# Reordering of the first four FFN activation units across PE, ScalarE and VectorE: up products, transposes and transposed-activation evacuation

A Trainium2 kernel in raw Bass, reviewed for correctness before it was run.

## The reference

~~~python
import math
import jax, jax.numpy as jnp
from jax import lax
import numpy as np
D_MODEL = 1024
BATCH = 1
SEQ = 256
DEPTH = 2
POOL_WINDOWS = (2, 4, 8, 16)
N_POOL_GROUPS = 4
POOL_GROUP_DIM = 64
POOL_WIDTH = N_POOL_GROUPS * POOL_GROUP_DIM
DIFF_HEADS = 6
DIFF_HEAD_DIM = 64
DIFF_V_DIM = 2 * DIFF_HEAD_DIM
DIFF_QK = 2 * DIFF_HEADS * DIFF_HEAD_DIM
DIFF_WIDTH = DIFF_HEADS * DIFF_V_DIM
DIFF_QBLOCK = 128
CONV_CH = 256
CONV_WIDTH = 31
MOBA_HEADS = 6
MOBA_HEAD_DIM = 128
MOBA_WIDTH = MOBA_HEADS * MOBA_HEAD_DIM
MOBA_BLOCK = 256
MOBA_TOPK = 3
MOBA_QCHUNK = 16
MIX_WIDTH = POOL_WIDTH + DIFF_WIDTH
AB_IN = POOL_WIDTH + 2 * DIFF_QK + DIFF_WIDTH
CD_IN = 2 * CONV_CH + 3 * MOBA_WIDTH
D_FF = -(-8 * D_MODEL // (3 * 256)) * 256
N_AB = (DEPTH + 1) // 2
N_CD = DEPTH // 2
EPS = 1e-6
NEG = -1e30
kernel_name = "hybrid_pool_diffattn_conformer_moba_trunk"
def rms_norm(x, g):
    x32 = x.astype(jnp.float32)
    y = x32 * lax.rsqrt(jnp.mean(jnp.square(x32), axis=-1, keepdims=True) + EPS)
    return (y * g).astype(x.dtype)
def layer_norm(x, g, b):
    x32 = x.astype(jnp.float32)
    mu = jnp.mean(x32, axis=-1, keepdims=True)
    var = jnp.mean(jnp.square(x32 - mu), axis=-1, keepdims=True)
    return ((x32 - mu) * lax.rsqrt(var + EPS) * g + b).astype(x.dtype)
def multiscale_pool(u, w_groups, scale):
    B_, S, _ = u.shape
    u32 = u.astype(jnp.float32)
    cs = jnp.cumsum(u32, axis=1)
    cs = jnp.concatenate([jnp.zeros_like(cs[:, :1]), cs], axis=1)
    pos = jnp.arange(S)
    outs = []
    for g, w in enumerate(POOL_WINDOWS):
        sl = slice(g * POOL_GROUP_DIM, (g + 1) * POOL_GROUP_DIM)
        c = cs[:, :, sl]
        upper = c[:, 1:]
        lower = jnp.pad(c, ((0, 0), (w - 1, 0), (0, 0)))[:, :S]
        cnt = jnp.minimum(pos + 1, w).astype(jnp.float32)[None, :, None]
        outs.append((upper - lower) / cnt - u32[:, :, sl])
    d = jnp.stack(outs, axis=2).astype(u.dtype)
    y = jnp.einsum('bsgc,gcd->bsgd', d, w_groups)
    return y.reshape(B_, S, POOL_WIDTH) * scale
def diff_attention(q, k, v, lam_params, subln_g, lam_init):
    B_, S = q.shape[:2]
    lp = lam_params.astype(jnp.float32)
    lam = jnp.exp(jnp.sum(lp[0] * lp[1])) - jnp.exp(jnp.sum(lp[2] * lp[3])) + lam_init
    kh = k.transpose(0, 2, 1, 3)
    vh = v.transpose(0, 2, 1, 3)
    nblk = S // DIFF_QBLOCK
    qb = q.reshape(B_, nblk, DIFF_QBLOCK, 2 * DIFF_HEADS, DIFF_HEAD_DIM).transpose(1, 0, 3, 2, 4)
    key_pos = jnp.arange(S)
    scale = DIFF_HEAD_DIM ** -0.5
    def block(args):
        q_blk, bi = args
        s = jnp.einsum('bhqd,bhkd->bhqk', q_blk, kh).astype(jnp.float32) * scale
        q_pos = bi * DIFF_QBLOCK + jnp.arange(DIFF_QBLOCK)
        s = jnp.where(key_pos[None, :] <= q_pos[:, None], s, NEG)
        p = jax.nn.softmax(s, axis=-1).reshape(B_, DIFF_HEADS, 2, DIFF_QBLOCK, S)
        a = p[:, :, 0] - lam * p[:, :, 1]
        return jnp.einsum('bhqk,bhkd->bhqd', a.astype(vh.dtype), vh)
    o = lax.map(block, (qb, jnp.arange(nblk)))
    o = rms_norm(o, subln_g) * (1.0 - lam_init)
    return o.transpose(1, 0, 3, 2, 4).reshape(B_, S, DIFF_WIDTH)
def conformer_conv(u, conv_w, conv_b, ln_g, ln_b):
    h = u[..., :CONV_CH] * jax.nn.sigmoid(u[..., CONV_CH:])
    h = lax.conv_general_dilated(
        h, conv_w[:, None, :], window_strides=(1,), padding=[(CONV_WIDTH - 1, 0)],
        dimension_numbers=('NWC', 'WIO', 'NWC'), feature_group_count=CONV_CH) + conv_b
    return jax.nn.silu(layer_norm(h, ln_g, ln_b))
def moba_attention(q, k, v):
    B_, S = q.shape[:2]
    Sp = -(-S // MOBA_BLOCK) * MOBA_BLOCK
    pad = ((0, 0), (0, Sp - S), (0, 0), (0, 0))
    q, k, v = [jnp.pad(t, pad).transpose(0, 2, 1, 3) for t in (q, k, v)]
    nb = Sp // MOBA_BLOCK
    topk = min(MOBA_TOPK, nb)
    k_blocks = k.reshape(B_, MOBA_HEADS, nb, MOBA_BLOCK, MOBA_HEAD_DIM)
    v_blocks = v.reshape(B_, MOBA_HEADS, nb, MOBA_BLOCK, MOBA_HEAD_DIM)
    k_mean = jnp.mean(k_blocks.astype(jnp.float32), axis=3).astype(k.dtype)
    nch = Sp // MOBA_QCHUNK
    qc = q.reshape(B_, MOBA_HEADS, nch, MOBA_QCHUNK, MOBA_HEAD_DIM).transpose(2, 0, 1, 3, 4)
    b_idx = jnp.arange(B_)[:, None, None, None]
    h_idx = jnp.arange(MOBA_HEADS)[None, :, None, None]
    blk_ids = jnp.arange(nb)
    own_off = jnp.arange(MOBA_BLOCK)
    scale = MOBA_HEAD_DIM ** -0.5
    def chunk(args):
        q_c, ci = args
        start = ci * MOBA_QCHUNK
        i = start // MOBA_BLOCK
        q_pos = start + jnp.arange(MOBA_QCHUNK)
        gate = jnp.einsum('bhqd,bhnd->bhqn', q_c, k_mean).astype(jnp.float32)
        gate = jnp.where(blk_ids < i, gate, NEG)
        _, idx = lax.top_k(gate, topk)
        valid = idx < i
        k_sel = k_blocks[b_idx, h_idx, idx]
        v_sel = v_blocks[b_idx, h_idx, idx]
        s_sel = jnp.einsum('bhqd,bhqjkd->bhqjk', q_c, k_sel).astype(jnp.float32) * scale
        s_sel = jnp.where(valid[..., None], s_sel, NEG).reshape(B_, MOBA_HEADS, MOBA_QCHUNK, topk * MOBA_BLOCK)
        k_own = lax.dynamic_slice_in_dim(k, i * MOBA_BLOCK, MOBA_BLOCK, axis=2)
        v_own = lax.dynamic_slice_in_dim(v, i * MOBA_BLOCK, MOBA_BLOCK, axis=2)
        s_own = jnp.einsum('bhqd,bhkd->bhqk', q_c, k_own).astype(jnp.float32) * scale
        s_own = jnp.where(i * MOBA_BLOCK + own_off[None, :] <= q_pos[:, None], s_own, NEG)
        p = jax.nn.softmax(jnp.concatenate([s_sel, s_own], axis=-1), axis=-1)
        p_sel = p[..., :topk * MOBA_BLOCK].reshape(B_, MOBA_HEADS, MOBA_QCHUNK, topk, MOBA_BLOCK).astype(v.dtype)
        p_own = p[..., topk * MOBA_BLOCK:].astype(v.dtype)
        return (jnp.einsum('bhqjk,bhqjkd->bhqd', p_sel, v_sel)
                + jnp.einsum('bhqk,bhkd->bhqd', p_own, v_own))
    o = lax.map(chunk, (qc, jnp.arange(nch)))
    return o.transpose(1, 0, 3, 2, 4).reshape(B_, Sp, MOBA_WIDTH)[:, :S]
def setup_inputs(seed: int = 0) -> dict:
    key = jax.random.key(seed)
    ks = jax.random.split(key, 20)
    f32 = jnp.float32
    def nrm(k, shape, s):
        return jax.random.normal(k, shape, f32) * s
    return {
        "x": nrm(ks[0], (BATCH, SEQ, D_MODEL), 1.0),
        "norm_mix_g": 1.0 + nrm(ks[1], (DEPTH, D_MODEL), 0.02),
        "norm_ffn_g": 1.0 + nrm(ks[2], (DEPTH, D_MODEL), 0.02),
        "norm_final_g": 1.0 + nrm(ks[3], (D_MODEL,), 0.02),
        "ab_w_in": nrm(ks[4], (N_AB, D_MODEL, AB_IN), D_MODEL ** -0.5),
        "ab_w_out": nrm(ks[5], (N_AB, MIX_WIDTH, D_MODEL), MIX_WIDTH ** -0.5),
        "pool_w": nrm(ks[6], (N_AB, N_POOL_GROUPS, POOL_GROUP_DIM, POOL_GROUP_DIM), POOL_GROUP_DIM ** -0.5),
        "pool_scale": 1.0 + nrm(ks[7], (N_AB, POOL_WIDTH), 0.02),
        "diff_lambda": nrm(ks[8], (N_AB, 4, DIFF_HEAD_DIM), 0.1),
        "diff_subln_g": 1.0 + nrm(ks[9], (N_AB, DIFF_V_DIM), 0.02),
        "cd_w_in": nrm(ks[10], (N_CD, D_MODEL, CD_IN), D_MODEL ** -0.5),
        "cd_w_out": nrm(ks[11], (N_CD, MIX_WIDTH, D_MODEL), MIX_WIDTH ** -0.5),
        "conv_w": nrm(ks[12], (N_CD, CONV_WIDTH, CONV_CH), CONV_WIDTH ** -0.5),
        "conv_b": nrm(ks[13], (N_CD, CONV_CH), 0.02),
        "conv_ln_g": 1.0 + nrm(ks[14], (N_CD, CONV_CH), 0.02),
        "conv_ln_b": nrm(ks[15], (N_CD, CONV_CH), 0.02),
        "ffn_w_gate": nrm(ks[16], (DEPTH, D_MODEL, D_FF), D_MODEL ** -0.5),
        "ffn_w_up": nrm(ks[17], (DEPTH, D_MODEL, D_FF), D_MODEL ** -0.5),
        "ffn_w_down": nrm(ks[18], (DEPTH, D_FF, D_MODEL), D_FF ** -0.5),
    }
def reference(x, norm_mix_g, norm_ffn_g, norm_final_g, ab_w_in, ab_w_out, pool_w, pool_scale,
              diff_lambda, diff_subln_g, cd_w_in, cd_w_out, conv_w, conv_b, conv_ln_g, conv_ln_b,
              ffn_w_gate, ffn_w_up, ffn_w_down):
    B_, S, _ = x.shape
    h = x
    for layer in range(DEPTH):
        xn = rms_norm(h, norm_mix_g[layer])
        j = layer // 2
        if layer % 2 == 0:
            proj = xn @ ab_w_in[j]
            o = POOL_WIDTH
            u_pool = proj[..., :o]
            q = proj[..., o:o + DIFF_QK].reshape(B_, S, 2 * DIFF_HEADS, DIFF_HEAD_DIM)
            k = proj[..., o + DIFF_QK:o + 2 * DIFF_QK].reshape(B_, S, 2 * DIFF_HEADS, DIFF_HEAD_DIM)
            v = proj[..., o + 2 * DIFF_QK:].reshape(B_, S, DIFF_HEADS, DIFF_V_DIM)
            lam_init = 0.8 - 0.6 * math.exp(-0.3 * layer)
            y_a = multiscale_pool(u_pool, pool_w[j], pool_scale[j])
            y_b = diff_attention(q, k, v, diff_lambda[j], diff_subln_g[j], lam_init)
            mix = jnp.concatenate([y_a, y_b], axis=-1) @ ab_w_out[j]
        else:
            proj = xn @ cd_w_in[j]
            o = 2 * CONV_CH
            u_conv = proj[..., :o]
            q = proj[..., o:o + MOBA_WIDTH].reshape(B_, S, MOBA_HEADS, MOBA_HEAD_DIM)
            k = proj[..., o + MOBA_WIDTH:o + 2 * MOBA_WIDTH].reshape(B_, S, MOBA_HEADS, MOBA_HEAD_DIM)
            v = proj[..., o + 2 * MOBA_WIDTH:].reshape(B_, S, MOBA_HEADS, MOBA_HEAD_DIM)
            y_c = conformer_conv(u_conv, conv_w[j], conv_b[j], conv_ln_g[j], conv_ln_b[j])
            y_d = moba_attention(q, k, v)
            mix = jnp.concatenate([y_c, y_d], axis=-1) @ cd_w_out[j]
        h = h + mix
        hn = rms_norm(h, norm_ffn_g[layer])
        h = h + (jax.nn.silu(hn @ ffn_w_gate[layer]) * (hn @ ffn_w_up[layer])) @ ffn_w_down[layer]
    return rms_norm(h, norm_final_g)
_drawn_inputs = setup_inputs
def setup_inputs(seed=0):
    import zlib
    import numpy as np
    out = dict(_drawn_inputs(seed))
    spreads = {}
    factors = {'norm_ffn_g': 3.253,
     'norm_final_g': 3.013,
     'pool_scale': 7.182,
     'diff_subln_g': 3.933,
     'conv_b': 5.781,
     'conv_ln_g': 8.0,
     'conv_ln_b': 8.0}
    for name, (base, spread) in spreads.items():
        noise = np.random.default_rng([zlib.crc32(name.encode()), seed]).standard_normal(out[name].shape)
        drawn = base * np.exp(spread * noise) if base else spread * noise
        out[name] = __import__('jax').numpy.asarray(drawn.astype(out[name].dtype))
    for name, factor in factors.items():
        out[name] = (out[name] * factor).astype(out[name].dtype)
    return out
~~~

## The kernel before

This version passed the check below.

Parts that the change does not touch are left out, as marked.

~~~python
import math
from contextlib import ExitStack
import concourse.bass as bass
from concourse import mybir
F32 = mybir.dt.float32
F32R = mybir.dt.float32r
BF16 = mybir.dt.bfloat16
ALU = mybir.AluOpType
ACT = mybir.ActivationFunctionType
AX_X = mybir.AxisListType.X
P = 128
HALVES = 2
EPS = 1e-6
NEG = -1e30
POOL_WINDOWS = (2, 4, 8, 16)
LAM_INIT = 0.8 - 0.6 * math.exp(-0.3 * 0)
IDENT_MADE = 3
MASK_MADE = IDENT_MADE + 3
CONSTS_MADE = MASK_MADE + 1 + sum(1 + (w - 1) for w in POOL_WINDOWS)
CONV_SWISHED = 5
SLAB = 2048
PARTED = 4
FIRST_SLABS = 2
FIRST_PARTS = 3
RAW_SLOTS = 3
SLOTS = 6
LOADS = 2
OUT_ROWS = ((2, 0, 4, 6), (2, 4, 6, 0))
NAT = (4, 5)
NCH = 11
SEVEN_AT = ((4, 8), (4, 8))
SPARE = RAW_SLOTS
EARLY = SPARE + 1
# ... lines 34 to 37 left out
def places():
# ... lines 39 to 55 left out
    for l in range(2):
# ... lines 57 to 64 left out
        for i in range(NCH):
# ... lines 66 to 88 left out
            if i - 1 not in SEVEN_AT[l]:
                for n in range(2):
                    slab(("up", l, i, n))
                if i:
                    slab(("down", l, before(l, i)))
# ... lines 94 to 96 left out
QK_BANKS = ((0, 1), (4, 5), (4, 5))
QK_PAIR_BANKS = (4, 5)
Q_FIRST = (0, 3)
R_BANK = 2
SCORE_BANKS = ((0, 1, 2), (0, 1, 2), (6, 4, 5))
PROB_T_BANKS = ((6, 7), (6, 2), (6, 4))
POOL_BANK = 1
OUT_BANK = (3, 7, 5)
Y_BANK = ((3, 7, 6), (3, 7, 7))
def trunk(nc, x, x_cols, norm_mix_g, norm_ffn_g, norm_final_g, params_in, slabs, out):
    SEQ, D = x.shape
    KC = D // P
    POOL = 256
    DFF = 2816
    TAPS = 31
    CONV = 256
    HEADS = 6
    HD = 128
    WIDTH = HEADS * HD
    HALFD = D // 2
# ... lines 117 to 119 left out
    out0 = [place["out", l] for l in range(2)]
    ffn0 = [place["up", l, 0, 0] for l in range(2)]
    SLABS = len(preps)
    assert slabs.shape[0] == len(loads) and params_in.shape[1] == 4 * P + 2 * (TAPS + 4)
    def unit_no(i, half):
        return 2 * half + i
    def up_slab(l, i):
        return place["up", l, i, 0]
    def down_slab(l, i):
        return place["down", l, i]
# ... lines 130 to 136 left out
    with ctx:
        def sb(name, shape, dt=F32):
            return ctx.enter_context(nc.sbuf_tensor(name, shape, dt))
        def sem(name):
            return ctx.enter_context(nc.semaphore(name))
# ... lines 142 to 171 left out
        with ExitStack() as mixing:
            def mix_sb(name, shape):
                return mixing.enter_context(nc.sbuf_tensor(name, shape, F32))
# ... lines 175 to 185 left out
        bank = ctx.enter_context(nc.psum_tensor("bank", [P, 8, 512], F32))
# ... lines 187 to 210 left out
        UPAD = 16
# ... lines 212 to 219 left out
        PAD = TAPS - 1
# ... lines 221 to 304 left out
        POWS = ([("norm", 0, 0), ("norm", 0, 1)] + [("head", j, 0) for j in range(3)]
# ... lines 306 to 315 left out
        SUMS = ("t1", "t3", "t2", "t4")
        LOW_AT = [[i for i in range(2, NCH - l) if not in_seven(l, i)] for l in range(2)]
        SEVEN_HALF, SEVEN_CHUNK, SEVEN_TURN_BANK = (0, 1, 1, 0), (1, 1, 0, 0), (7, 4, 7, 6)
        LAST_TURN_BANK = (7, 4, 6, 7)
        EDGE = (0, 1)
        LAST_ACT = (2, half_of_acts(1, NCH - 1))
        TURNED = [2 * j + half for j in EDGE for half in range(HALVES)]
# ... lines 323 to 439 left out
        def _(act):
            A = nc.scalar.activation
# ... lines 442 to 607 left out
                split_his(m + 7, m + 8)
                v_evac(1)
                act.wait_ge(branch_t, 3)
                A(conv_in[:, :, PAD:PAD + SEQ], bank[:, 6, :].rearrange("p (c t) -> p c t", c=2), ACT.Copy,
                  scale=0.5).then_inc(branch_act, 1)
                last_v_evac(0)
                split_his(m + 9)
                last_v_evac(1)
                split_his(m + 10)
                copy_tile(0, 0)
                copy_tile(0, 1)
                copy_tile(0, 2)
                copy_tile(0, 3)
                split_his(o)
                copy_tile(1, 0)
                exps(1, 0)
                copy_tile(1, 1)
                split_his(o + 1)
                copy_tile(1, 2)
                normalize(0)
                copy_tile(1, 3)
                probT_evac(1, 0)
                copy_tile(2, 0)
                y_hi_evac(1, 0)
                exps(1, 1)
                split_his(o + 2)
                copy_tile(2, 1)
                normalize(1)
                copy_tile(2, 2)
                split_his(o + 3)
                copy_tile(2, 3)
                probT_evac(1, 1)
                exps(1, 2)
                y_hi_evac(1, 1)
                split_his(f)
                probT_evac(1, 2)
                split_his(f + 1)
                y_hi_evac(1, 2)
                act.wait_ge(branch_t, 5)
                for c in range(2):
                    A(conv_in[:, c, 0:SEQ], bank[:, 5, c * 256:(c + 1) * 256], ACT.Tanh,
                      bias=chan_half[:, c, 1:2], scale=chan_half[:, c, 0:1]).then_inc(branch_act, 1)
                act.wait_ge(branch_dve, CONV_SWISHED)
                A(yT_hi[:, :, 0:2, :].rearrange("p h c t -> p c h t"),
                  conv_acc.rearrange("p c (h t) -> p c h t", h=2), ACT.Copy, scale=0.5).then_inc(branch_act, 1)
                split_his(f + 2)
            def last_squares():
                for n, c in enumerate((slice(0, HALFD), slice(HALFD, HALFD + 256))):
                    act.wait_ge(h_added, 15 + n)
                    act.wait_ge(squared, 18 + n)
                    A(xn[:, c], h[:, 1, c], ACT.Square, scale=float(D) ** -0.5, accum_out=sumsq[:, 2 + n:3 + n])\
                        .then_inc(squared, 1)
            def last_scale(half):
                act.wait_ge(pow_done, pow_no("norm", 4, half))
                act.wait_ge(gain_used, 2 + half)
                c = slice(0, HALFD) if half else slice(HALFD, 2 * HALFD)
                A(h[:, half, c], gained[:, 1 - half, :], ACT.Copy, scale=rstd[:, half:half + 1]).then_inc(last_scaled, 1)
            def ffn_act(l):
                U = 2 * NCH * l
                def silu(i, half, p):
                    if half == 0:
                        act.wait_ge(up_done, up_no(l, i))
                    else:
                        act.wait_ge(slab_used, up_slab(l, i) + 2)
                    A(tmp_t[:, p, :], bank[:, 4 + p, 0:256], ACT.Silu).then_inc(silu_done, 1)
                def at_hi_evac(n, p, ip, half):
                    act.wait_ge(act_t, turn_no(l, n))
                    A(actT_hi[:, half, 2 * ip:2 * ip + 2, :].rearrange("p k t -> p (k t)"),
                      bank[:, 6 + p, 0:256], ACT.Copy).then_inc(at_hi, 1)
                f = ffn0[l]
                norm_squares(2 * l + 1, 0)
                norm_hi(2 * l + 1, 0)
                split_his(f + 3)
                norm_squares(2 * l + 1, 1)
                for b in range(2):
                    act.wait_ge(xt_lo, norm_no(2 * l + 1, 0, b) + 1)
                    A(forms[:, 0, 4 * b:4 * b + 4, :], bank[:, 6 + b, :].rearrange("p (k t) -> p k t", k=4),
                      ACT.Copy).then_inc(x_kept, 1)
                silu(0, 0, 0)
                norm_hi(2 * l + 1, 1)
                split_his(f + 4)
                silu(1, 0, 1)
                at_hi_evac(0, 0, 0, 0)
                split_his(f + 5)
                silu(0, 1, 0)
                split_his(f + 6, f + 7)
                at_hi_evac(1, 1, 1, 0)
                silu(1, 1, 1)
                at_hi_evac(2, 0, 0, 1)
                at_hi_evac(3, 1, 1, 1)
                def pair_low(i, q):
                    if l == 0 and i == NCH - 1:
                        act.wait_ge(up_done, last_up_no(q))
                    else:
                        act.wait_ge(slab_used, up_slab(l, i) + q + 1)
                    act.wait_ge(act_ready, U + 2 * i + q - 1)
                    b = 4 + 2 * q
                    A(gate_up[:, q, :, :], bank[:, b:b + 2, SEQ:2 * SEQ], ACT.Copy).then_inc(low_copied, 1)
                def gate_silu(n, q):
                    act.wait_ge(summed, sum_no(l, n))
                    A(act_sb[:, q, :], gate_up[:, q, 0, :], ACT.Silu).then_inc(silu_done, 1)
                def act_hi(n, q, ip):
                    act.wait_ge(act_ready, U + n + 1)
                    A(actT_hi[:, :, 2 * ip + q, :], act_sb[:, q, :].rearrange("p (h t) -> p h t", h=HALVES),
                      ACT.Copy).then_inc(at_hi, 1)
                def chunk(i, p):
                    s = up_slab(l, i) + 3
                    pair_low(i, 0)
                    split_hi(s)
                    gate_silu(2 * i, 0)
                    split_hi(s + 1)
                    if i == 2 and SEVEN_AT[l]:
                        forms_split()
                    act_hi(2 * i, 0, p)
                    pair_low(i, 1)
                    split_hi(s + 2)
                    gate_silu(2 * i + 1, 1)
                    act_hi(2 * i + 1, 1, p)
                def second_before_seven(i, p):
                    a = i + 2
                    pair_low(i, 0)
                    split_hi(up_slab(l, i + 1) + 1)
                    gate_silu(2 * i, 0)
                    split_hi(place["down", l, i])
                    act_hi(2 * i, 0, p)
                    if i == 2:
                        forms_split()
                    pair_low(i, 1)
                    split_hi(place["b11", l, a])
                    gate_silu(2 * i + 1, 1)
                    act_hi(2 * i + 1, 1, p)
                    split_sum_hi(l, a, "t1")
                def chunk_before_seven(i, p):
                    a = i + 1
                    pair_low(i, 0)
                    gate_silu(2 * i, 0)
                    split_sum_hi(l, a, "t3")
                    act_hi(2 * i, 0, p)
                    pair_low(i, 1)
                    split_sum_hi(l, a, "t2")
                    gate_silu(2 * i + 1, 1)
                    act_hi(2 * i + 1, 1, p)
                def forms_split():
                    act.wait_ge(forms_made, l + 1)
                    A(forms_hi[:, :, :, :], forms[:, :, :, :], ACT.Copy).then_inc(forms_hi_ready, 1)
                def seven_copy(a):
                    act.wait_ge(slab_used, place["b11", l, a] + 1)
                    act.wait_ge(act_ready, U + 2 * a - 1)
                    A(sum_a, bank[:, 4, :], ACT.Copy).then_inc(seven_copied, 1)
                def seven_silu(a, j):
                    act.wait_ge(seven_added, 7 * seven_no(l, a) + (4, 5, 6, 7)[j])
                    if j >= 2:
                        act.wait_ge(act_ready, U + 2 * a + j - 1)
                    A(seven_tmp[j % 2], seven_out[j][:, 0:256], ACT.Silu).then_inc(silu_done, 1)
                def seven_hi(a, j):
                    act.wait_ge(act_t, seven_turn_no(l, a, j))
                    half, ip = SEVEN_HALF[j], half_of_acts(l, a + SEVEN_CHUNK[j])
                    A(actT_hi[:, half, 2 * ip:2 * ip + 2, :].rearrange("p k t -> p (k t)"),
                      bank[:, turn_bank(l, a, j), 0:256], ACT.Copy).then_inc(at_hi, 1)
                def seven(a):
                    split_hi(place["down", l, a - 1])
                    seven_copy(a)
                    split_hi(place["b22", l, a])
                    split_hi(place["b21", l, a])
                    split_sum_hi(l, a, "t4")
                    seven_silu(a, 0)
                    split_hi(place["down", l, a + 1])
                    seven_silu(a, 1)
                    split_hi(up_slab(l, a + 2))
# ... lines 777 to 846 left out
        def _(dve):
            V = nc.vector
# ... lines 849 to 1184 left out
                split_los(o + 2)
                maxima(1, 2)
                dve.wait_ge(branch_t, 4)
                for half in range(HALVES):
                    last = V.bn_stats(stats[:, half, :], bank[:, 5, half * 256:(half + 1) * 256])
                link(last)
                for half in range(HALVES):
                    last = V.bn_aggr(mv[:, half, :], stats[:, half, :])
                link(last)
                V.tensor_scalar(meansq[:, 2:4], mv[:, :, 1], EPS, None, ALU.add).then_inc(pow_asked, 1)
                normalize(2)
                y_lo_evac(1, 1)
                dve.wait_ge(pow_done, pow_no("ln", 0))
                for half in range(HALVES):
                    last = V.tensor_scalar(ln[:, half, :], bank[:, 5, half * 256:(half + 1) * 256],
                                           mv[:, half, 0:1], rstd[:, 2 + half:3 + half], ALU.subtract, ALU.mult)
                last.then_inc(branch_dve, 1)
                split_los(o + 3)
                split_lo_half(f, 0)
                y_lo_evac(1, 2)
                split_lo_half(f, 1)
                dve.wait_ge(branch_act, 8)
                for c in range(2):
                    last = V.tensor_scalar(conv_acc[:, c, :], bank[:, 5, c * 256:(c + 1) * 256],
                                           chan[:, c, TAPS + 1:TAPS + 2], chan[:, c, TAPS + 2:TAPS + 3],
                                           ALU.mult, ALU.add)
                link(last)
                V.scalar_tensor_tensor(conv_acc[:, :, :], conv_in[:, :, 0:SEQ], 1.0, conv_acc[:, :, :],
                                       ALU.add, ALU.mult).then_inc(branch_dve, 1)
                split_lo_half(f + 1, 0)
                dve.wait_ge(branch_act, 9)
                dve.wait_ge(branch_dve, CONV_SWISHED)
                for half in range(HALVES):
                    last = V.scalar_tensor_tensor(
                        yT_lo[:, half, 0:2, :], conv_acc[:, :, half * P:(half + 1) * P], 0.5,
                        yT_hi[:, half, 0:2, :].bitcast(F32), ALU.mult, ALU.subtract)
                last.then_inc(branch_lo, 1)
            def ffn_dve(l):
                U = 2 * NCH * l
                def activate(n, p):
                    dve.wait_ge(silu_done, U + n + 1)
                    V.tensor_tensor(tmp_a[:, p, :], bank[:, 4 + p, 256:512], tmp_t[:, p, :], ALU.mult)\
                        .then_inc(act_ready, 1)
                def at_lo_evac(n, np_, ip, half):
                    dve.wait_ge(at_hi, U + n + 1)
                    hi = actT_hi[:, half, 2 * ip:2 * ip + 2, :].rearrange("p k t -> p (k t)")
                    lo = actT_lo[:, half, 2 * ip:2 * ip + 2, :].rearrange("p k t -> p (k t)")
                    V.tensor_tensor(lo, bank[:, 6 + np_, 0:256], hi.bitcast(F32), ALU.subtract).then_inc(at_lo, 1)
                def make_forms():
                    n = KC // 2
                    a11, a12, a21, a22 = (forms[:, h, k:k + n, :] for h in (1, 0) for k in (0, n))
                    link(V.tensor_tensor(forms[:, 1, :, :], xT_hi[:, 1, :, :].bitcast(F32),
                                         xT_lo[:, 1, :, :].bitcast(F32), ALU.add))
                    dve.wait_ge(x_kept, 2 * l + 2)
                    link(V.tensor_tensor(a22, a21, a22, ALU.add))
                    link(V.tensor_tensor(a21, a11, a21, ALU.subtract))
                    link(V.tensor_tensor(a11, a22, a11, ALU.subtract))
                    V.tensor_tensor(a12, a12, a11, ALU.subtract).then_inc(forms_made, 1)
                f = ffn0[l]
                if l == 1:
                    split_lo_half(f + 1, 1)
                    split_lo_half(f + 2, 0)
                norm_add(2 * l + 1, 0)
                norm_scale(2 * l + 1, 0)
                if l == 0:
                    for b in range(2):
                        split_lo_half(f + 2, b)
                        norm_lo(2 * l + 1, 0, (b,))
                    norm_add(2 * l + 1, 1)
                    split_los(f + 3)
                    norm_scale(2 * l + 1, 1)
                else:
                    norm_lo(2 * l + 1, 0, (0,))
                    split_lo_half(f + 2, 1)
                    norm_lo(2 * l + 1, 0, (1,))
                    norm_add(2 * l + 1, 1)
                    norm_scale(2 * l + 1, 1)
                    split_los(f + 3)
                activate(0, 0)
                norm_lo(2 * l + 1, 1)
                split_los(f + 4)
                activate(1, 1)
                at_lo_evac(0, 0, 0, 0)
                split_los(f + 5)
                activate(2, 0)
                split_los(f + 6, f + 7)
                at_lo_evac(1, 1, 1, 0)
                activate(3, 1)
                at_lo_evac(2, 0, 0, 1)
                make_forms()
                at_lo_evac(3, 1, 1, 1)
                def pair_sum(i, q):
                    b = 4 + 2 * q
                    if l == 1 and i == NCH - 1:
                        dve.wait_ge(slab_used, up_slab(l, i) + q + 1)
                        V.reduce_sum(gate_up[:, q, :, :], bank[:, b:b + 2, :].rearrange("p m (s t) -> p m t s", s=2),
                                     AX_X).then_inc(summed, 1)
                    else:
                        dve.wait_ge(low_copied, 2 * (len(LOW_AT[0]) if l else 0) + 2 * LOW_AT[l].index(i) + q + 1)
                        V.tensor_tensor(gate_up[:, q, :, :], bank[:, b:b + 2, 0:SEQ], gate_up[:, q, :, :],
                                        ALU.add).then_inc(summed, 1)
                def swiglu(n, q):
                    dve.wait_ge(silu_done, U + n + 1)
                    V.tensor_tensor(act_sb[:, q, :], act_sb[:, q, :], gate_up[:, q, 1, :], ALU.mult)\
                        .then_inc(act_ready, 1)
                def act_lo(n, q, ip):
                    dve.wait_ge(at_hi, U + n + 1)
                    V.tensor_tensor(actT_lo[:, :, 2 * ip + q, :], act_sb[:, q, :].rearrange("p (h t) -> p h t", h=HALVES),
                                    actT_hi[:, :, 2 * ip + q, :].bitcast(F32), ALU.subtract).then_inc(at_lo, 1)
                def chunk(i, p):
                    s = up_slab(l, i) + 3
                    pair_sum(i, 0)
                    split_lo(s)
                    swiglu(2 * i, 0)
                    split_lo(s + 1)
                    act_lo(2 * i, 0, p)
                    if i == 2 and SEVEN_AT[l]:
                        split_forms()
                    pair_sum(i, 1)
                    split_lo(s + 2)
                    swiglu(2 * i + 1, 1)
                    act_lo(2 * i + 1, 1, p)
                def split_forms():
                    dve.wait_ge(forms_hi_ready, l + 1)
                    V.tensor_tensor(forms_lo[:, :, :, :], forms[:, :, :, :], forms_hi[:, :, :, :].bitcast(F32),
                                    ALU.subtract).then_inc(forms_ready, 1)
                def block_add(a, m):
                    raws = place["raw", l, a]
                    for r, made in ((raws[0], raws[1]), (raws[2],), (), (raws[3],))[m]:
                        dve.wait_ge(raw_loaded[r], made)
                    x, y, z, e = (raw_of(r) for r, _ in raws)
                    o, p, q = ((x, y, x), (y, z, y), (x, z, x), (x, e, x))[m]
                    V.tensor_tensor(o, p, q, ALU.subtract).then_inc(block_sum, 1)
                def seven_lo(a, *names):
                    for name in names:
                        split_lo(place[name, l, a])
                def second_before_seven(i, p):
                    a = i + 2
                    pair_sum(i, 0)
                    split_lo(up_slab(l, i + 1) + 1)
                    swiglu(2 * i, 0)
                    split_lo(down_slab(l, i))
                    act_lo(2 * i, 0, p)
                    if i == 2:
                        split_forms()
                    pair_sum(i, 1)
                    seven_lo(a, "b11")
                    swiglu(2 * i + 1, 1)
                    block_add(a, 0)
                    act_lo(2 * i + 1, 1, p)
                    block_add(a, 1)
                def chunk_before_seven(i, p):
                    a = i + 1
                    pair_sum(i, 0)
                    seven_lo(a, "t1")
                    swiglu(2 * i, 0)
                    block_add(a, 2)
                    act_lo(2 * i, 0, p)
                    seven_lo(a, "t3")
                    pair_sum(i, 1)
                    seven_lo(a, "t2")
                    swiglu(2 * i + 1, 1)
                    act_lo(2 * i + 1, 1, p)
                def seven_add(a, m):
                    name, b, o, i = (("t2", 6, sum_d, sum_a), ("t1", 5, sum_b, sum_d), ("t3", 7, sum_d, sum_d),
                                     ("t1", 5, sum_c, sum_d), ("b22", 4, sum_b, sum_b), ("b21", 5, sum_a, sum_a),
                                     ("t4", 6, sum_d, sum_d))[m]
                    if m == 0:
                        dve.wait_ge(seven_copied, seven_no(l, a) + 1)
# ... lines 1354 to 1464 left out
        def _(pe):
            T = nc.tensor
# ... lines 1467 to 1748 left out
                    qk_chunk(2)
                    y_transposes(0)
                    attend(l, 1, pool_map)
                    scores(l, 2)
                    out_slab(l, 0, 0)
                    out_slab(l, 0, 1, (0,))
                    y_transposes(1)
                    out_slab(l, 0, 1, (1,))
                    out_slab(l, 1, 0, (0,))
                    attend(l, 2, lambda: out_slab(l, 1, 0, (1,)))
                    out_slab(l, 1, 1)
                    out_slab(l, 2, 0, (0,))
                    y_transposes(2)
                    out_slab(l, 2, 0, (1,))
                    out_slab(l, 3, 0)
                    out_slab(l, 2, 1)
                    out_slab(l, 3, 1, (0,))
                    norm_transposes(st + 1, 0, (0,))
                    out_slab(l, 3, 1, (1,))
                    norm_transposes(st + 1, 0, (1,))
                else:
                    for sub in range(4):
                        qk_pair_tile(0, sub)
                    qk_pair_tile(1, 0)
                    scores(l, 0)
                    for sub in range(1, 4):
                        qk_pair_tile(1, sub)
                    turn_probs(l, 0)
                    qk_pair_tile(2, 0)
                    scores(l, 1)
                    weigh_values(l, 0)
                    for sub in range(1, 4):
                        qk_pair_tile(2, sub)
                    turn_probs(l, 1)
                    out_slab(l, 0, 0, (0,))
                    pe.wait_ge(probT_a, 6)
                    scores(l, 2)
                    weigh_values(l, 1)
                    conv_transposes()
                    out_slab(l, 0, 0, (1,))
                    out_slab(l, 0, 1)
                    attend(l, 2, lambda: out_slab(l, 1, 0, (0,)))
                    out_slab(l, 1, 0, (1,))
                    layer_norm_transposes()
                    out_slab(l, 1, 1, (0,))
                    out_slab(l, 1, 1, (1,))
                    out_slab(l, 2, 0)
                    out_slab(l, 3, 0)
                    out_slab(l, 2, 1)
                    out_slab(l, 3, 1, (0,))
                    norm_transposes(st + 1, 0, (0,))
                    out_slab(l, 3, 1, (1,))
                    norm_transposes(st + 1, 0, (1,))
            def ffn(l):
                U, f, e = 2 * NCH * l, ffn0[l], NCH - 1
                def up(i, half, n, static, st=None, midway=None):
                    if n >= 2:
                        pe.wait_ge(act_ready, U + n - 1)
                    unit(up_slab(l, i), static, half, 4 + i,
                         release=half == 1, done=up_done, st=st, midway=midway)
                def transposes(n, p):
                    pe.wait_ge(act_ready, U + n + 1)
                    if n >= 2:
                        pe.wait_ge(at_lo, U + n - 1)
                    for k in range(2):
                        last = T.transpose(bank[:, 6 + p, k * P:(k + 1) * P], tmp_a[:, p, k * P:(k + 1) * P],
                                           ident[:, :])
                    last.then_inc(act_t, 1)
                def down(i, n, static, half, ip, first=False, final=False, between=None, blocks=(0, 1), slabs=1, release=None):
                    pe.wait_ge(at_lo, U + n + 1)
                    for b in blocks:
                        rows_product(down_slab(l, i), static, half, b, actT_hi[:, half, 2 * ip:2 * ip + 2, :],
                                     actT_lo[:, half, 2 * ip:2 * ip + 2, :], first, final, slabs, release)
                        if b == 0 and between:
                            between()
                st = 2 * l + 1
                up(0, 0, 0, f, st=st)
                def second_half_transposes():
                    pe.wait_ge(x_kept, 2 * l + 2)
                    norm_transposes(st, 1)
                up(1, 0, 1, f + 2, midway=second_half_transposes)
                pe.wait_ge(xt_lo, norm_no(st) + 3)
                transposes(0, 0)
                up(0, 1, 2, f, st=st)
                transposes(1, 1)
                up(1, 1, 3, f + 2)
                transposes(2, 0)
                down(0, 0, f + 4, 0, 0, first=True)
                down(0, 2, f + 4, 1, 0, first=True)
                transposes(3, 1)
                def pair(s, static, b, done=None, between=None):
                    pe.wait_ge(lo_ready, s + 1)
                    for m in range(2):
                        if m and between:
                            between()
                        for k in range(KC):
                            hi, _ = w_part(static, 2 * k * P + m * P, P)
                            T.matmul(bank[:, b + m, :], hi, xT[:, k, :, :, :], start=k == 0, stop=False)
                        for k in range(KC):
                            _, lo = w_part(static, 2 * k * P + m * P, P)
                            last = T.matmul(bank[:, b + m, 0:SEQ], lo, xT_hi[:, :, k, :], start=False, stop=k == KC - 1)
                    last.then_inc(done or slab_used, 1)
                def chunk(i, halves=(0, 1)):
                    s, d = up_slab(l, i), before(l, i)
                    paired = i - 1 not in EDGE and not in_seven(l, i - 1)
                    if paired:
                        pe.wait_ge(summed, sum_no(l, 2 * i - 2))
                    else:
                        pe.wait_ge(act_ready, U + 2 * i - 1)
                    pair(s, s, 4)
                    if paired:
                        pe.wait_ge(summed, sum_no(l, 2 * i - 1))
                    else:
                        pe.wait_ge(at_lo, U + 2 * i)
                    pair(s + 1, s + 1, 6)
                    for half in halves:
                        down(d, 2 * i - 1, down_slab(l, d), half, half_of_acts(l, d))
                def product(name, a, b, hi, lo, midway=None):
                    s, n = place[name, l, a], KC // 2
                    pe.wait_ge(lo_ready, s + 1)
                    for k in range(n):
                        if k == 1 and midway:
                            midway()
                        w1, w2 = w_part(s, k * 512, 512)
                        last = split_product(bank[:, b, :], hi[:, k, :], lo[:, k, :], w1, w2, k == 0, k == n - 1)
                    last.then_inc(slab_used, 1)
                def seven(a):
                    b, c = a + 1, 7 * seven_no(l, a)
                    n = KC // 2
                    (a11, a12), (_, a22) = (tuple((xT_hi[:, h, k:k + n, :], xT_lo[:, h, k:k + n, :]) for k in (0, n))
                                            for h in (1, 0))
                    (s2, s4), (s3, s1) = (tuple((forms_hi[:, h, k:k + n, :], forms_lo[:, h, k:k + n, :]) for k in (0, n))
                                          for h in (1, 0))
                    def turn(j):
                        pe.wait_ge(act_ready, U + 2 * a + j + 1)
                        for k in range(2):
                            last = T.transpose(bank[:, turn_bank(l, a, j), k * P:(k + 1) * P],
                                               seven_out[j][:, k * P:(k + 1) * P], ident[:, :])
                        last.then_inc(act_t, 1)
                    pe.wait_ge(summed, sum_no(l, 2 * a - 2))
                    product("b11", a, 4, *a11)
                    pe.wait_ge(forms_ready, l + 1)
                    product("t1", a, 5, *s1)
                    pe.wait_ge(summed, sum_no(l, 2 * a - 1))
                    product("t3", a, 7, *s3)
                    product("t2", a, 6, *s2)
                    for half in range(HALVES):
                        down(a - 1, 2 * a - 1, down_slab(l, a - 1), half, half_of_acts(l, a - 1))
                    pe.wait_ge(seven_copied, seven_no(l, a) + 1)
                    product("b22", a, 4, *s4)
                    pe.wait_ge(seven_added, c + 4)
                    product("b21", a, 5, *a12)
                    def first_turns():
                        turn(0)
                        turn(1)
                    def last_turns():
                        turn(2)
                        turn(3)
                    product("t4", a, 6, *a22, midway=first_turns)
                    down(b, 2 * a, down_slab(l, b), 0, half_of_acts(l, b))
                    if ends_mixed(l, a):
                        pe.wait_ge(at_lo, U + 2 * a + 2)
                        pe.wait_ge(seven_added, c + 6)
                        pair(up_slab(l, e), up_slab(l, e), 4, up_done, last_turns)
                    else:
                        down(b, 2 * a + 1, down_slab(l, b), 1, half_of_acts(l, b), between=last_turns)
# ... lines 1915 to 1961 left out
_INS = ["x", "x_cols", "norm_mix_g", "norm_ffn_g", "norm_final_g", "params_in", "slabs"]
def kernel(**inputs):
# ... lines 1964 to 1976 left out
    a["params_in"] = _np.concatenate(
        [a["pool_w"].reshape(2, 2, 64, 64).transpose(1, 2, 0, 3).reshape(128, 128),
         _np.tile(a["diff_subln_g"].reshape(1, 128), (128, 1)), _np.tile(a["diff_lambda"].reshape(1, 256), (128, 1)),
# ... lines 1980 to 1986 left out
    for l in range(2):
# ... lines 1988 to 1997 left out
        slabs += [rows(w_out, 128 * k0) for k0 in OUT_ROWS[l]]
        gate, up, down = (a[k][l] for k in ("ffn_w_gate", "ffn_w_up", "ffn_w_down"))
        def block(i, j):
            return columns(4 * j, 4, (gate, 256 * i, 256), (up, 256 * i, 256))
        for key, _, _ in places()[0]:
            if key[0] == "up" and key[1] == l:
                i, n = key[2:]
                slabs.append(block(i, n) if i < 2 else
                             columns(0, 8, (gate, 256 * i + 128 * n, 128), (up, 256 * i + 128 * n, 128)))
            elif key[0] == "block" and key[1] == l:
                slabs.append(block(*key[2:]))
# ... lines 2009 to 2013 left out
    for name in _INS:
        t = _np.ascontiguousarray(a[name])
        arrays[f"in_{name}"] = t
        args.append(nc.dram_tensor(f"in_{name}", t.shape, _mybir.dt.from_np(t.dtype), kind="ExternalInput").ap())
    args.append(nc.dram_tensor("out", a["x"].shape, _mybir.dt.float32, kind="ExternalOutput").ap())
# ... lines 2019 to 2022 left out
~~~

## The change

At the start of each FFN layer, the tensor engine runs the third up product, `up(0, 1, 2, f, st=st)`, before the first activation's transpose. ScalarE and VectorE are reordered to match. Both take the third unit's SiLU and gating multiply first, evacuate the first two transposed activations back to back, and then split slabs f+6 and f+7. The arithmetic, the banks and the semaphore counts stay as they were.

~~~diff
--- before.py
+++ after.py
@@ -686,13 +686,13 @@
                 silu(0, 0, 0)
                 norm_hi(2 * l + 1, 1)
                 split_his(f + 4)
                 silu(1, 0, 1)
-                at_hi_evac(0, 0, 0, 0)
                 split_his(f + 5)
                 silu(0, 1, 0)
+                at_hi_evac(0, 0, 0, 0)
+                at_hi_evac(1, 1, 1, 0)
                 split_his(f + 6, f + 7)
-                at_hi_evac(1, 1, 1, 0)
                 silu(1, 1, 1)
                 at_hi_evac(2, 0, 0, 1)
                 at_hi_evac(3, 1, 1, 1)
                 def pair_low(i, q):
@@ -1263,13 +1263,13 @@
                 activate(0, 0)
                 norm_lo(2 * l + 1, 1)
                 split_los(f + 4)
                 activate(1, 1)
-                at_lo_evac(0, 0, 0, 0)
                 split_los(f + 5)
                 activate(2, 0)
+                at_lo_evac(0, 0, 0, 0)
+                at_lo_evac(1, 1, 1, 0)
                 split_los(f + 6, f + 7)
-                at_lo_evac(1, 1, 1, 0)
                 activate(3, 1)
                 at_lo_evac(2, 0, 0, 1)
                 make_forms()
                 at_lo_evac(3, 1, 1, 1)
@@ -1827,10 +1827,10 @@
                     pe.wait_ge(x_kept, 2 * l + 2)
                     norm_transposes(st, 1)
                 up(1, 0, 1, f + 2, midway=second_half_transposes)
                 pe.wait_ge(xt_lo, norm_no(st) + 3)
+                up(0, 1, 2, f, st=st)
                 transposes(0, 0)
-                up(0, 1, 2, f, st=st)
                 transposes(1, 1)
                 up(1, 1, 3, f + 2)
                 transposes(2, 0)
                 down(0, 0, f + 4, 0, 0, first=True)
~~~

## The check

The check is the build for the chip, then a run in the instruction-level simulator with its race detector on. The run must end, and the outputs must be finite and agree with the reference within bounds. The ways it can end:

A. it passes
B. a data race: two accesses to the same memory (SBUF, PSUM or DRAM) that nothing orders, a PSUM bank conflict among them
C. a semaphore race: a wait that different increments can meet, or an increment or clear that is not ordered with a wait and can change what the wait sees
D. deadlock or hang: instructions wait on each other for ever, whether the build finds the cycle, the simulator stops, or the run times out
E. NaN or inf turns up in an output or on the way
F. wrong values: finite, but they differ from the reference by more than the check allows
G. a read of memory that was never written or still holds another tile's data, or an access out of bounds
H. the build refuses the kernel: no space, an operand or instruction that the hardware rules do not allow, or a check of the builder such as low-precision accumulation
I. the chip stops the program with an error

## The review, before the run

**tmp_a, slot 0 (highest risk).** `activate(n, p)` on VectorE writes `tmp_a[:, p, :]`. `transposes(n, p)` on PE reads `tmp_a[:, p, k * P:(k + 1) * P]`. There are two slots for four units: n=0 and n=2 share slot 0, n=1 and n=3 share slot 1. So `activate(2, 0)` must come after `transposes(0, 0)` has read slot 0.

`activate` itself has one wait, `dve.wait_ge(silu_done, U + n + 1)`. It never waits on `act_t`. The write-after-read order was therefore implicit, and the old code had it twice:
- On PE, `transposes(0, 0)` preceded `up(0, 1, 2, ...)`. `silu(0, 1, 0)` waits `slab_used >= up_slab(l, 0) + 2`, which that product raises, so `silu_done = U+3` implied the transpose was done.
- On VectorE, `at_lo_evac(0, 0, 0, 0)` preceded `activate(2, 0)`. It waits `at_hi >= U+1`, which ScalarE raises only after waiting on `act_t`.

The change removes both. On PE the order is now `up(0, 1, 2)`, then `transposes(0, 0)`. The releasing increment of `slab_used` belongs to the product and fires before the transpose. ScalarE then runs `silu(0, 1, 0)` and raises `silu_done` to U+3. VectorE passes its wait and overwrites slot 0.

VectorE's preceding instructions are `activate(1, 1)` (wait U+2) and `split_los(f + 5)`. The latter depends on a weight slab and its slot's earlier user (f-1 with six slots), not on `act_t`. ScalarE's `at_hi_evac(0, ...)` now follows `silu(0, 1, 0)`, so it carries no order either.

Nothing orders the PE read of `tmp_a[:, 0, :]` against the VectorE write. Both start from the end of the same product: two fp32 transposes on one side, a 256-column SiLU and then a multiply on the other. The transposes may well win in time and give correct numbers, but no semaphore edge says so. This occurs in both layers.

**tmp_a, slot 1.** `transposes(1, 1)` still precedes `up(1, 1, 3)`. `silu(1, 1, 1)` waits for that product, so `activate(3, 1)` is ordered. VectorE's `at_lo_evac(1, ...)` also precedes it. Safe.

**tmp_t.** `silu(0, 1, 0)` rewrites slot 0 after `up(0, 1, 2)`, which waits `act_ready >= U+1`, so `activate(0, 0)` has read it. Slot 1 is the same with U+2. Safe.

**Banks 4 and 5.** The third and fourth products wait `act_ready` at U+1 and U+2 before overwriting. Safe.

**Banks 6 and 7.** The wait on `xt_lo` still precedes the transposes, and they now come no earlier than before. `transposes(2, 0)` waits `at_lo >= U+1` before reusing bank 6, `transposes(3, 1)` waits U+2 for bank 7. ScalarE and VectorE read one bank in turn through `at_hi`. Safe.

**Counts.** `act_t`, `at_hi`, `at_lo`, `silu_done` and `act_ready` keep the same increments in the same unit order. No wait takes a new meaning.

**Deadlock.** `up(0, 1, 2)` needs `activate(0, 0)` and the second half's `norm_lo`, both earlier on VectorE. The two transposes need only `act_ready` U+1 and U+2, so ScalarE's back-to-back evacuations are fed before slabs f+6 and f+7 are split. `down(0, ...)` uses f+4, already split. No cycle is visible.

**Numerics, shapes, initialisation.** No operand, dtype or view changes. If the unordered write did land early, unit 0 would be transposed from unit 2's values. A detector that follows semaphore order reports the missing edge regardless of that timing.

**Least trusted place:** `activate(2, 0)` placed before `at_lo_evac(0, 0, 0, 0)`, together with `transposes(0, 0)` placed after `up(0, 1, 2, f, st=st)`. Restoring either old order, or waiting on `act_t` for unit 0 in `activate(2, 0)`, would close it.

Chances: A 8%, B 86%, C 1%, D 2%, E 0%, F 2%, G 1%, H 0%, I 0%.

Forecast: B.

## The result

The version failed with a data race.

~~~text
RaceCondition: Single-core race (core 0)
WRITE(work) without proper synchronization with prior op READ(work) which is PE instruction #669, but this WRITE is only synchronized with PE instructions through #668.
Prior Instruction I-3299 :  PE Matmult wait:S[act_ready]>=1 out=[dt.float32@bank_set+3072:[[4096, 128], [1, 128]]] in=[dt.float32@ident_set:[[128, 128], [1, 128]], dt.float32@work_set+512:[[1536, 128], [1, 128]]] start_tensor_calc=True stop_tensor_calc=True is_transpose=True tile_size=(128, 128) tile_position=(0, 0) 
Current Instruction I-1646 : DVE TensorTensor wait:S[silu_done]>=3 out=[dt.float32@work_set+512:[[1536, 128], [1, 256]]] in=[dt.float32@bank_set+2304:[[4096, 128], [1, 256]], dt.float32@work_set:[[1536, 128], [1, 256]]] op=AluOpType.mult  update:S[act_ready]++1
~~~

## The repair

A later version passed the same check. Against the failing version:

~~~diff
--- before.py
+++ after.py
@@ -1259,20 +1259,20 @@
                     norm_lo(2 * l + 1, 0, (1,))
                     norm_add(2 * l + 1, 1)
                     norm_scale(2 * l + 1, 1)
                     split_los(f + 3)
                 activate(0, 0)
                 norm_lo(2 * l + 1, 1)
                 split_los(f + 4)
                 activate(1, 1)
                 split_los(f + 5)
+                at_lo_evac(0, 0, 0, 0)
                 activate(2, 0)
-                at_lo_evac(0, 0, 0, 0)
                 at_lo_evac(1, 1, 1, 0)
                 split_los(f + 6, f + 7)
                 activate(3, 1)
                 at_lo_evac(2, 0, 0, 1)
                 make_forms()
                 at_lo_evac(3, 1, 1, 1)
                 def pair_sum(i, q):
                     b = 4 + 2 * q
                     if l == 1 and i == NCH - 1:
~~~

## Why

**The fault.** `tmp_a` has two slots for four units. `transposes(0, 0)` reads slot 0 on PE through `tmp_a[:, p, k * P:(k + 1) * P]`. `activate(2, 0)` on VectorE overwrites slot 0 through `V.tensor_tensor(tmp_a[:, p, :], ...)`. The only wait inside `activate` is `dve.wait_ge(silu_done, U + n + 1)`, which says that the SiLU of the unit is ready, not that the old slot contents have been read.

**How the order was lost.** Before the change, program order on the engines supplied the missing guarantee in three places:
- PE issued `transposes(0, 0)` before `up(0, 1, 2, f, st=st)`, and the SiLU of unit 2 waits for that product.
- ScalarE ran `at_hi_evac(0, 0, 0, 0)`, which waits on `act_t`, before `silu(0, 1, 0)`.
- VectorE ran `at_lo_evac(0, 0, 0, 0)`, which waits on `at_hi`, before `activate(2, 0)`.

The change turned all three round. The remaining chain into `activate(2, 0)` is: product `up(0, 1, 2)`, then `slab_used`, then `silu(0, 1, 0)`, then `silu_done`. It ends at the product, and `transposes(0, 0)` comes after the product on PE.

**The message matches.**
- The prior instruction is a transpose with `wait:S[act_ready]>=1`. That is `U + n + 1` with U = 0 and n = 0, so layer 0, unit 0.
- Its output, `bank_set+3072`, is 6 × 512, the start of bank 6. With 128 columns from `work_set+512` it is the k = 0 half of `transposes(0, 0)`.
- The current instruction waits `silu_done>=3`, so n = 2. It reads `bank_set+2304` = 4 × 512 + 256, which is `bank[:, 4, 256:512]`. It writes 256 elements at `work_set+512`, all of slot 0.
- The write is ordered only through PE #668 and the read is #669. This fits #668 being the last instruction of `up(0, 1, 2)`, which now directly precedes the transposes. The body of `unit` is left out, so that identification is inferred.

**The repair.** It moves one line: `at_lo_evac(0, 0, 0, 0)` goes back before `activate(2, 0)`. VectorE then waits `at_hi >= U + 1`. ScalarE raises that in `at_hi_evac(0, 0, 0, 0)`, after `act.wait_ge(act_t, ...)`. PE raises `act_t` on the last transpose of unit 0. The overwrite is therefore ordered after both halves of the read. This is a real cure: it adds a chain of semaphores from the reader to the writer, in both layers since the code is shared by `l`.

The repaired order makes no cycle. `up(0, 1, 2)` and `transposes(0, 0)` need `act_ready` only at U + 1, which `activate(0, 0)` raises earlier on VectorE. The repaired version passed.

**What could stay.** The PE swap and the ScalarE reordering remain in the passing version. They removed two of the three old guarantees, so the race needed them too, but with the third restored this pair is ordered. Moving the unit-1 evacuation ahead of slabs f+6 and f+7 also remains. Slot 1 was never exposed: `transposes(1, 1)` still precedes `up(1, 1, 3, f + 2)`.

**Not settled.** The message printed here holds one report. The k = 1 half and layer 1 race by the same code, but no run shows them. No run shows whether wrong values ever arose. By the code, restoring only the PE order or only the ScalarE order would also close the hole (not run).

## On a chip

The missing order is real on a chip: if VectorE wrote before PE had read, unit 0 would be transposed partly from unit 2's values, with no error. It would probably stay hidden, since the transposes sit directly behind the product while the write must first wait for a 256-column SiLU, about 186 + 0.833 × 256 ≈ 400 ns by the Trainium skill's page "ScalarE: Activation LUTs". The code does not guarantee that margin and no chip run is shown.

## The review in hindsight

The forecast and the cause were right. The deciding step was to treat `tmp_a` as two slots for four units and to ask what orders the second write with the first read: "It never waits on `act_t`. The write-after-read order was therefore implicit". Following the release of unit 2's SiLU back to the product, and noticing that the transpose now follows that product, gave exactly the pair of instructions in the message.

One small flaw: the review says the old code had the order "twice". It was there three times, since ScalarE's `at_hi_evac(0, 0, 0, 0)` also stood before `silu(0, 1, 0)` and waits on `act_t`. The review names that move only later, and leaves the ScalarE order out of its list of cures.

The statement that `split_los(f + 5)` carries no order from `act_t` rested on a helper whose body is left out. The message's "only synchronized with PE instructions through #668" bears it out.

## What to carry to other kernels

When instructions are reordered across several engines, list every buffer slot that is used again and find the semaphore chain from each of its readers to its next writer. A write that waits only for its own inputs may have been safe because of a neighbouring instruction's wait, and moving that neighbour past it can remove the order without changing any count. Here, putting one such wait back before the write ordered this pair, and the version passed with the other moves kept; in another kernel each chain has to be traced again.
